# Host-side packing of the small parameter vectors and the gate up-projection, with the first activation loads reordered

A Trainium2 kernel in Tile, reviewed for correctness before it was run.

## The reference

~~~python
import jax, jax.numpy as jnp
from jax import lax
import numpy as np
D_MODEL = 1024
BATCH = 1
SEQ = 1024
DEPTH = 1
GRID_W = 64
CTX_LEN = 256
GLA_HEADS = 4
GLA_DK = D_MODEL // 2
GLA_DV = D_MODEL
GLA_HK = GLA_DK // GLA_HEADS
GLA_HV = GLA_DV // GLA_HEADS
GLA_RANK = 16
GLA_GATE_NORM = 16.0
GLA_CHUNK = 64
CONV_CH = D_MODEL
CONV_K = 3
N_EXPERTS = 16
EC_CAPACITY = 2
D_EXPERT = 2 * D_MODEL
N_MOD = 6
EPS = 1e-6
P_IN = 2 * GLA_DK + 2 * GLA_DV + 2 * GLA_RANK + 3 * CONV_CH + 2 * D_MODEL
kernel_name = "hybrid_gla_shortconv_ecmoe_dit"
def rms_norm(x, g):
    xf = x.astype(jnp.float32)
    y = xf * lax.rsqrt(jnp.mean(xf * xf, axis=-1, keepdims=True) + EPS)
    return (y * g.astype(jnp.float32)).astype(x.dtype)
def adaln(cond, w_ada, b_ada):
    mod = jax.nn.silu(cond) @ w_ada + b_ada
    return [m[:, None, :] for m in jnp.split(mod, N_MOD, axis=-1)]
def modulate(h, shift, scale):
    return h * (1.0 + scale) + shift
def to_heads(t, hd):
    return t.reshape(t.shape[0], t.shape[1], GLA_HEADS, hd).transpose(0, 2, 1, 3)
def project(h, w_in, w_a_up, b_a):
    z = h @ w_in
    offs = np.cumsum([GLA_DK, GLA_DK, GLA_DV, GLA_DV, GLA_RANK, GLA_RANK,
                      CONV_CH, CONV_CH, CONV_CH, D_MODEL])
    q, k, v, g, lr_f, lr_b, u, bg, cg, r_gla, r_conv = jnp.split(z, offs, axis=-1)
    la_f = jax.nn.log_sigmoid(lr_f @ w_a_up[0] + b_a[0]) / GLA_GATE_NORM
    la_b = jax.nn.log_sigmoid(lr_b @ w_a_up[1] + b_a[1]) / GLA_GATE_NORM
    q = to_heads(q * (GLA_HK ** -0.5), GLA_HK)
    return (q, to_heads(k, GLA_HK), to_heads(v, GLA_HV), g,
            to_heads(la_f, GLA_HK), to_heads(la_b, GLA_HK), u, bg, cg, r_gla, r_conv)
def gla_chunked(q, k, v, log_a, s0):
    bsz, h, n, _ = q.shape
    dv = v.shape[-1]
    nc = n // GLA_CHUNK
    rs = lambda t: t.astype(jnp.float32).reshape(bsz, h, nc, GLA_CHUNK, t.shape[-1])
    q, k, v, log_a = rs(q), rs(k), rs(v), rs(log_a)
    b = jnp.cumsum(log_a, axis=-2)
    b_last = b[..., -1:, :]
    q_in = q * jnp.exp(b)
    k_in = k * jnp.exp(-b)
    k_dec = k * jnp.exp(b_last - b)
    mask = jnp.tril(jnp.ones((GLA_CHUNK, GLA_CHUNK), dtype=bool))
    scores = jnp.where(mask, jnp.einsum('bhcld,bhcmd->bhclm', q_in, k_in), 0.0)
    o_intra = jnp.einsum('bhclm,bhcme->bhcle', scores, v)
    u = jnp.einsum('bhcld,bhcle->bhcde', k_dec, v)
    decay = jnp.exp(b_last[..., 0, :])
    def step(s, inp):
        dec_c, u_c = inp
        return dec_c[..., None] * s + u_c, s
    s_fin, s_prev = lax.scan(step, s0.astype(jnp.float32),
                             (jnp.moveaxis(decay, 2, 0), jnp.moveaxis(u, 2, 0)))
    s_prev = jnp.moveaxis(s_prev, 0, 2)
    o = o_intra + jnp.einsum('bhcld,bhcde->bhcle', q_in, s_prev)
    return o.reshape(bsz, h, n, dv), s_fin
def gla_final_state(k, v, log_a):
    k, v, log_a = k.astype(jnp.float32), v.astype(jnp.float32), log_a.astype(jnp.float32)
    b = jnp.cumsum(log_a, axis=2)
    return jnp.einsum('bhnd,bhne->bhde', k * jnp.exp(b[:, :, -1:, :] - b), v)
def centred_conv3(u, w):
    up = jnp.pad(u, [(0, 0)] * (u.ndim - 2) + [(1, 1), (0, 0)])
    return up[..., :-2, :] * w[0] + up[..., 1:-1, :] * w[1] + up[..., 2:, :] * w[2]
def flip_seq(t):
    return jnp.flip(t, axis=2)
def token_mixer(proj, grid_rows, s0_f, s0_b, gla_norm_g, gla_w_o, conv_w, conv_w_out, merge_w_out):
    q, k, v, g, la_f, la_b, u, bg, cg, r_gla, r_conv = proj
    bsz, n, _ = u.shape
    dt = u.dtype
    o_f, s_f = gla_chunked(q, k, v, la_f, s0_f)
    o_b, s_b = gla_chunked(flip_seq(q), flip_seq(k), flip_seq(v), flip_seq(la_b), s0_b)
    o = o_f + flip_seq(o_b)
    o = rms_norm(o, gla_norm_g).transpose(0, 2, 1, 3).reshape(bsz, n, GLA_DV).astype(dt)
    y_gla = (o * jax.nn.silu(g)) @ gla_w_o
    cu = cg * u
    if grid_rows is None:
        conv = centred_conv3(cu, conv_w)
    else:
        conv = centred_conv3(cu.reshape(bsz, grid_rows, GRID_W, CONV_CH), conv_w).reshape(bsz, n, CONV_CH)
    y_conv = (bg * conv) @ conv_w_out
    merged = jax.nn.sigmoid(r_gla) * y_gla + jax.nn.sigmoid(r_conv) * y_conv
    return merged @ merge_w_out, s_f, s_b
def context_states(proj):
    _, k, v, _, la_f, la_b = proj[:6]
    s_f = gla_final_state(k, v, la_f)
    s_b = gla_final_state(flip_seq(k), flip_seq(v), flip_seq(la_b))
    return s_f, s_b
def expert_choice_ffn(h, w_router, w_gate, w_up, w_down):
    bsz, n, d = h.shape
    cap = EC_CAPACITY * n // N_EXPERTS
    aff = jax.nn.softmax((h @ w_router).astype(jnp.float32), axis=-1)
    gates, idx = lax.top_k(jnp.swapaxes(aff, 1, 2), cap)
    xe = jax.vmap(lambda hb, ib: hb[ib])(h, idx)
    hid = jax.nn.silu(jnp.einsum('becd,edf->becf', xe, w_gate)) * jnp.einsum('becd,edf->becf', xe, w_up)
    ye = jnp.einsum('becf,efd->becd', hid, w_down) * gates[..., None].astype(h.dtype)
    return jax.vmap(lambda yb, ib: jnp.zeros((n, d), yb.dtype).at[ib.reshape(-1)].add(yb.reshape(-1, d)))(ye, idx)
def setup_inputs(seed: int = 0) -> dict:
    key = jax.random.key(seed)
    ks = jax.random.split(key, 21)
    D = D_MODEL
    def nrm(k, shape, s):
        return jax.random.normal(k, shape, jnp.float32) * s
    return {
        "x": nrm(ks[0], (BATCH, SEQ, D), 1.0),
        "c": nrm(ks[1], (BATCH, D), 1.0),
        "ctx": nrm(ks[2], (BATCH, CTX_LEN, D), 1.0),
        "c_ctx": nrm(ks[3], (D,), 1.0),
        "w_ada": nrm(ks[4], (DEPTH, D, N_MOD * D), 0.5 * D ** -0.5),
        "b_ada": nrm(ks[5], (DEPTH, N_MOD * D), 0.01),
        "norm1_g": 1.0 + nrm(ks[6], (DEPTH, D), 0.05),
        "norm2_g": 1.0 + nrm(ks[7], (DEPTH, D), 0.05),
        "w_in": nrm(ks[8], (DEPTH, D, P_IN), D ** -0.5),
        "gla_w_a_up": nrm(ks[9], (DEPTH, 2, GLA_RANK, GLA_DK), GLA_RANK ** -0.5),
        "gla_b_a": nrm(ks[10], (DEPTH, 2, GLA_DK), 0.1),
        "gla_norm_g": 1.0 + nrm(ks[11], (DEPTH, GLA_HV), 0.05),
        "gla_w_o": nrm(ks[12], (DEPTH, GLA_DV, D), GLA_DV ** -0.5),
        "conv_w": nrm(ks[13], (DEPTH, CONV_K, CONV_CH), CONV_K ** -0.5),
        "conv_w_out": nrm(ks[14], (DEPTH, CONV_CH, D), CONV_CH ** -0.5),
        "merge_w_out": nrm(ks[15], (DEPTH, D, D), D ** -0.5),
        "router_w": nrm(ks[16], (DEPTH, D, N_EXPERTS), D ** -0.5),
        "exp_w_gate": nrm(ks[17], (DEPTH, N_EXPERTS, D, D_EXPERT), D ** -0.5),
        "exp_w_up": nrm(ks[18], (DEPTH, N_EXPERTS, D, D_EXPERT), D ** -0.5),
        "exp_w_down": nrm(ks[19], (DEPTH, N_EXPERTS, D_EXPERT, D), D_EXPERT ** -0.5),
        "final_g": 1.0 + nrm(ks[20], (D,), 0.05),
    }
def reference(x, c, ctx, c_ctx, w_ada, b_ada, norm1_g, norm2_g, w_in, gla_w_a_up, gla_b_a,
              gla_norm_g, gla_w_o, conv_w, conv_w_out, merge_w_out, router_w,
              exp_w_gate, exp_w_up, exp_w_down, final_g):
    bsz, n, _ = x.shape
    rows = n // GRID_W
    c_ctx_b = jnp.broadcast_to(c_ctx, c.shape)
    for i in range(DEPTH):
        sh1, sc1, gt1, sh2, sc2, gt2 = adaln(c, w_ada[i], b_ada[i])
        csh1, csc1, cgt1, csh2, csc2, cgt2 = adaln(c_ctx_b, w_ada[i], b_ada[i])
        mixer_w = (gla_norm_g[i], gla_w_o[i], conv_w[i], conv_w_out[i], merge_w_out[i])
        hc = modulate(rms_norm(ctx, norm1_g[i]), csh1, csc1)
        pc = project(hc, w_in[i], gla_w_a_up[i], gla_b_a[i])
        if i < DEPTH - 1:
            zero_state = jnp.zeros((bsz, GLA_HEADS, GLA_HK, GLA_HV), jnp.float32)
            yc, s_f, s_b = token_mixer(pc, None, zero_state, zero_state, *mixer_w)
        else:
            s_f, s_b = context_states(pc)
        h = modulate(rms_norm(x, norm1_g[i]), sh1, sc1)
        y, _, _ = token_mixer(project(h, w_in[i], gla_w_a_up[i], gla_b_a[i]), rows, s_f, s_b, *mixer_w)
        x = x + gt1 * y
        h = modulate(rms_norm(x, norm2_g[i]), sh2, sc2)
        x = x + gt2 * expert_choice_ffn(h, router_w[i], exp_w_gate[i], exp_w_up[i], exp_w_down[i])
        if i < DEPTH - 1:
            ctx = ctx + cgt1 * yc
            hc = modulate(rms_norm(ctx, norm2_g[i]), csh2, csc2)
            ctx = ctx + cgt2 * expert_choice_ffn(hc, router_w[i], exp_w_gate[i], exp_w_up[i], exp_w_down[i])
    return rms_norm(x, final_g)
_drawn_inputs = setup_inputs
def setup_inputs(seed=0):
    import zlib
    import numpy as np
    out = dict(_drawn_inputs(seed))
    spreads = {}
    factors = {'ctx': 5.584,
     'c_ctx': 8.0,
     'b_ada': 5.036,
     'norm2_g': 4.853,
     'gla_w_a_up': 2.853,
     'gla_b_a': 8.0,
     'gla_norm_g': 8.0}
    for name, (base, spread) in spreads.items():
        noise = np.random.default_rng([zlib.crc32(name.encode()), seed]).standard_normal(out[name].shape)
        drawn = base * np.exp(spread * noise) if base else spread * noise
        out[name] = __import__('jax').numpy.asarray(drawn.astype(out[name].dtype))
    for name, factor in factors.items():
        out[name] = (out[name] * factor).astype(out[name].dtype)
    return out
~~~

## The kernel before

This version passed the check below.

Parts that the change does not touch are left out, as marked.

~~~python
from contextlib import ExitStack
import concourse.bass as bass
import concourse.tile as tile
from concourse import mybir
from concourse.masks import make_identity
from concourse._compat import with_exitstack
F32 = mybir.dt.float32
F32R = mybir.dt.float32r
I32 = mybir.dt.int32
U32 = mybir.dt.uint32
U8 = mybir.dt.uint8
BF16 = mybir.dt.bfloat16
AF = mybir.ActivationFunctionType
OP = mybir.AluOpType
AX = mybir.AxisListType
D = 1024
N = 1024
NCTX = 256
KT = 8
H = 4
DK = 128
DV = 256
C = 128
NCH = N // C
NE = 16
CAP = 128
DE = 2048
EPS = 1e-6
O_Q, O_K, O_V, O_G, O_LR, O_U, O_BG, O_CG, O_RG, O_RC = 0, 512, 1024, 2048, 3072, 3104, 4128, 5152, 6176, 7200
@with_exitstack
def block_kernel(ctx: ExitStack, tc, x, c, cx, c_ctx, w_ada, b_ada, norm1_g, norm2_g, w_in, w_a_up, b_a,
                 gla_norm_g, gla_w_o, conv_w, conv_w_out, merge_w_out, router_w,
                 w_gate, w_up, w_down, final_g, out):
    nc = tc.nc
    V, S, G, T = nc.vector, nc.scalar, nc.gpsimd, nc.tensor
    x, cx, out = x[0], cx[0], out[0]
    w_ada, w_in, w_a_up, gla_w_o = w_ada[0], w_in[0], w_a_up[0], gla_w_o[0]
    conv_w_out, merge_w_out, router_w = conv_w_out[0], merge_w_out[0], router_w[0]
    w_gate, w_up, w_down = w_gate[0], w_up[0], w_down[0]
    def open_pool(name, side="left", bufs=1):
        cm = tc.tile_pool(name=name, bufs=bufs, side=side, reuse_waits="tile")
        return cm, cm.__enter__()
    def close(cm):
        cm.__exit__(None, None, None)
    dram = ctx.enter_context(tc.tile_pool(name="dram", bufs=1, space=bass.MemoryType.DRAM))
    psum = ctx.enter_context(tc.tile_pool(name="psum", bufs=8, space=bass.MemoryType.PSUM))
    const = ctx.enter_context(tc.tile_pool(name="const", bufs=1))
    const.tile([128, 40], F32, name="pad")
    top = ctx.enter_context(tc.tile_pool(name="top", bufs=1, side="right"))
    top.tile([128, 56], F32, name="pad")
    small = ctx.enter_context(tc.tile_pool(name="small", bufs=2))
    xpool = ctx.enter_context(tc.tile_pool(name="xp", bufs=8))
    wp, wts = open_pool("wts")
    nx = [0]
    def X(name, dt=F32R):
        i = nx[0] % 8
        nx[0] += 1
        return xpool.tile([128, 2048], dt, name=name, tag="X" if i > 1 else "X2", bufs=6 if i > 1 else 2)
    def ps(name="ps"):
        return psum.tile([128, 512], F32, name=name, tag="ps")
    def split(hi, lo, src):
        S.copy(hi, src)
        V.tensor_sub(lo, src, hi.bitcast(F32))
# ... lines 64 to 106 left out
    WRAW, WHL = 3, 3
    def w_load(u):
        src, nk, cols, scale = u
        raw = wts.tile([128, 1024], F32, name="wraw", tag="wraw", bufs=WRAW)
        nc.sync.dma_start(raw.rearrange("p (k c) -> p k c", k=nk), src.rearrange("(k p) c -> p k c", p=128))
        return raw
    def w_halve(u, raw):
# ... lines 114 to 117 left out
        hi = wts.tile([128, 1024], F32R, name="whi", tag="whi", bufs=WHL)
        lo = wts.tile([128, 1024], F32R, name="wlo", tag="wlo", bufs=WHL)
# ... lines 120 to 137 left out
    for k in range(KT):
        units.append((w_in[k * 128:(k + 1) * 128, O_V:O_V + 1024], 1, 1024, None))
    for h in range(H):
        uz(w_in[:, O_K + h * DK:O_K + (h + 1) * DK])
    for h in range(H):
        um(w_in[:, O_V + h * DV:O_V + (h + 1) * DV])
        uz(w_in[:, O_Q + h * DK:O_Q + (h + 1) * DK], "dve" if h == 0 else None)
        uz(w_in[:, O_K + h * DK:O_K + (h + 1) * DK], "dve" if h == 0 else None)
        for j in range(4):
            b_ = O_RG if h < 2 else O_RC
            j = 4 * (h % 2) + j
            uz(w_in[:, b_ + j * 128:b_ + (j + 1) * 128])
    for j in range(2):
        uz(w_in[:, O_U + j * 128:O_U + (j + 1) * 128])
    BASE = len(units)
    for j in range(8):
        uz(conv_w_out[:, j * 128:(j + 1) * 128])
    for f in range(2):
        for j in range(8):
            uz(gla_w_o[:, j * 128:(j + 1) * 128], lambda k: vcol("gn", k % 2))
    ws = Stream(units, w_load, w_halve, WRAW, 1)
    ws.limit = BASE
    def get_m():
        a, b = ws.get(2), ws.get(2)
        return lambda k: (a if k < 4 else b)(k % 4)
    mhalf = const.tile([128, 8], F32, name="mhalf")
    V.memset(mhalf, -0.5)
    def rstd_of(dst, ssq, n, cols, eng=None):
        a = small.tile([128, cols], F32, name="rs_a", tag="rs_a", bufs=4)
        r = small.tile([128, cols], F32, name="rs_r", tag="rs_r", bufs=4)
        t = small.tile([128, cols], F32, name="rs_t", tag="rs_t", bufs=4)
        eng = eng or V
        eng.tensor_scalar(a, ssq, 1.0 / n, EPS, op0=OP.mult, op1=OP.add)
        G.tensor_tensor(r, a, mhalf[:, :cols], op=OP.pow)
        eng.tensor_mul(t, r, r)
        eng.tensor_mul(t, t, a)
        eng.tensor_scalar(t, t, -0.5, 1.5, op0=OP.mult, op1=OP.add)
        eng.tensor_mul(dst, r, t)
    ident = const.tile([128, 128], F32, name="ident")
    make_identity(nc, ident)
    ones = const.tile([128, 128], F32, name="ones")
    V.memset(ones, 1.0)
    jm = small.tile([128, 2, 128], I32, name="jm", bufs=1)
    G.iota(jm, pattern=[[0, 2], [1, 128]], base=0, channel_multiplier=-1)
    maskf = const.tile([128, 256], U8, name="maskf")
    maskb = const.tile([128, 256], U8, name="maskb")
    V.tensor_scalar(maskf, jm.rearrange("p a b -> p (a b)"), 0, None, op0=OP.is_ge)
    V.tensor_scalar(maskb, jm.rearrange("p a b -> p (a b)"), 0, None, op0=OP.is_le)
    vrow = small.tile([128, 128], F32, name="vrow", bufs=1)
    V.memset(vrow, 0.0)
    r0 = 0
    VO = {}
    for nm, ap in (("c", c.rearrange("a (r q) -> (a r) q", q=128)), ("cctx", c_ctx.rearrange("(r q) -> r q", q=128)),
                   ("b_ada", b_ada[:, :2 * D].rearrange("a (r q) -> (a r) q", q=128)),
                   ("g1", norm1_g.rearrange("a (r q) -> (a r) q", q=128)),
                   ("g2", norm2_g.rearrange("a (r q) -> (a r) q", q=128)),
                   ("conv", conv_w.rearrange("a w (r q) -> (a w r) q", q=128)),
                   ("b_a", b_a.rearrange("a w (r q) -> (a w r) q", q=128)),
                   ("gn", gla_norm_g.rearrange("a (r q) -> (a r) q", q=128))):
        n = ap.shape[0]
        nc.scalar.dma_start(vrow[r0:r0 + n, :], ap)
        VO[nm] = r0
        r0 += n
    vps = ps()
    T.transpose(vps[:, :128], vrow, ident)
    vec = const.tile([128, 128], F32, name="vec")
    V.tensor_copy(vec, vps[:, :128])
    def vcol(nm, i=0, n=1):
        return vec[:, VO[nm] + i:VO[nm] + i + n]
    cS = const.tile([128, 2, KT], F32, name="cS")
    sg_ = small.tile([128, 2 * KT], F32, name="sg_")
    S.activation(sg_, vec[:, 0:16], AF.Exp, scale=-1.0)
    V.tensor_scalar(sg_, sg_, 1.0, None, op0=OP.add)
    V.reciprocal(sg_, sg_)
    V.tensor_mul(cS.rearrange("p a b -> p (a b)"), sg_, vec[:, 0:16])
    gp, gpool = open_pool("gp", "right")
    gpool.tile([128, 56], F32, name="pad")
    hp, gw = open_pool("gw", "right")
    hpool = gw
    GB = 15
    def g4(name, dt=F32):
        return gw.tile([128, N], dt, name=name, tag="g4", bufs=GB)
    def g2(name, dt=F32):
        return gw.tile([128, 512], dt, name=name, tag="g2", bufs=5)
    q4 = g4
    def load_into(xt, src, t):
        nc.sync.dma_start(xt, src[t * 128:(t + 1) * 128, :])
        return xt
    def load_rows(src, t0, n):
        return [load_into(q4("xt"), src, t0 + t) for t in range(n)]
    def norm_rows(xs):
        for xt in xs:
            sq = gw.tile([128, D], BF16, name="sq", tag="g2", bufs=5)
            ssq = small.tile([128, 1], F32, name="ssq_h", tag="ssq_h")
            S.activation(sq, xt, AF.Square, accum_out=ssq)
            rs = small.tile([128, 1], F32, name="rs_h", tag="rs_h")
            rstd_of(rs, ssq, D, 1)
            V.tensor_scalar(xt, xt, rs, None, op0=OP.mult)
    def transposed(xs, k, p, o):
        for t, xt in enumerate(xs):
            T.transpose(p[:, o + t * 128:o + (t + 1) * 128], xt[:, k * 128:(k + 1) * 128], ident)
    def modulated(p, k, cond, hi, lo):
        w = hi.shape[1]
        y = g2("yt")
        g, b = G1[:, k, cond:cond + 1], mod[:, k, cond:cond + 1]
        if k % 2:
            V.tensor_scalar(y[:, :w], p, g, b, op0=OP.mult, op1=OP.add)
        else:
            S.activation(y[:, :w], p, AF.Identity, bias=b, scale=g)
        split(hi, lo, y[:, :w])
        return y
    y_d = dram.tile([8, 128, N], F32, name="y_d")
    xc = load_rows(cx, 0, 2)
    pairs = []
    def load_pair():
        j = len(pairs)
        t = X("adaw", F32)
        t3 = t.rearrange("p (k c) -> p k c", k=8)
        for b in range(2):
            nc.sync.dma_start(t3[:, :, b * 128:(b + 1) * 128],
                              w_ada[:, b * D + j * 128:b * D + (j + 1) * 128].rearrange("(k p) c -> p k c", p=128))
        pairs.append(t3)
    load_pair()
    lrraw = hpool.tile([128, KT, 32], F32, name="lrraw")
    nc.sync.dma_start(lrraw, w_in[:, O_LR:O_LR + 32].rearrange("(k p) c -> p k c", p=128))
    ws.fill(1)
    load_pair()
    ws.fill(2)
    war = q4("war")
    G.memset(war, 0.0)
    for d in range(2):
        for s in range(3):
            nc.scalar.dma_start(war[32 * s + 16 * d:32 * s + 16 * d + 16, d * 512:(d + 1) * 512], w_a_up[d])
    smask = gpool.tile([128, N + 1], BF16, name="smask")
    G.memset(smask, 1.0)
    G.memset(smask[:, 0:N + 1:C], 0.0)
    AFZ = [gpool.tile([128, 256], F32, name=f"az{d}") for d in range(2)]
    for d in range(2):
        G.memset(AFZ[d], 0.0)
    mod = const.tile([128, 16, 2], F32, name="mod")
    G1 = const.tile([128, KT, 2], F32, name="G1")
    cS32 = hpool.tile([128, KT, 32], F32, name="cS32")
    G.memset(cS32, 0.0)
    V.tensor_copy(cS32[:, :, 0:2], cS.rearrange("p a k -> p k a"))
    def ada_mm(j):
        p = ps()
        for k in range(KT):
            q = 32 * (k % 4)
            T.matmul(p[q:q + 32, :256], cS32[:, k], pairs[j][:, k], start=(k < 4), stop=(k >= 4))
        a = hpool.tile([128, 256], F32, name="ada", tag="A", bufs=2)
        V.tensor_copy(a, p[:, :256])
        return a
    def ada_cols(j, a):
        p = ps()
        for b in range(2):
            T.transpose(p[:, b * 128:(b + 1) * 128], a[:, b * 128:(b + 1) * 128], ident)
        t = small.tile([128, 2, 2], F32, name="adat", tag="adat")
        V.tensor_reduce(t, p[:, :256].rearrange("p (b q c) -> p b c q", b=2, q=4)[:, :, 0:2, :], axis=AX.X, op=OP.add)
        V.tensor_tensor(mod[:, j:16:8, :], t, vec[:, VO["b_ada"] + j:VO["b_ada"] + 16:8, None].to_broadcast([128, 2, 2]),
                        op=OP.add)
        V.tensor_scalar(G1[:, j, :], mod[:, 8 + j, :], 1.0, vcol("g1", j), op0=OP.add, op1=OP.mult)
    def split_lr():
        for t, eng in ((lrh, 0), (lrl, 1)):
# ... lines 301 to 307 left out
                    V.tensor_tensor(t4[:, k], lrraw[:, k, None, :].to_broadcast([128, 4, 32]), h4[:, k].bitcast(F32),
                                    op=OP.subtract)
    hcX = [(q4("hch", F32R), q4("hcl", F32R)) for g in range(2)]
    hcT = [tuple(a[:, (k % 4) * 256:(k % 4 + 1) * 256] for a in hcX[k // 4]) for k in range(KT)]
    def ctx_in(k):
        p = ps()
        transposed(xc, k, p, 0)
        modulated(p[:, :NCTX], k, 1, *hcT[k])
    ada_cols(0, ada_mm(0))
    norm_rows(xc)
    lrh = g4("lrh", F32R)
    lrl = g4("lrl", F32R)
    split_lr()
    ctx_in(0)
    wa = gpool.tile([96, 2, 512], F32R, name="wa")
    wah = q4("wah", F32R)
    wa_ = wa.rearrange("p a b -> p (a b)")
    S.copy(wa_[0:64], war[0:64])
    S.copy(wah[64:96], war[64:96])
    V.tensor_sub(wa_[64:96], war[64:96], wah[64:96].bitcast(F32))
    xl, xl2 = [], []
    pv = [[ps() for hf in range(2)] for t in range(2)]
    plr = ps()
    for j in range(KT):
        if j + 2 < KT:
            load_pair()
        if 1 <= j < 5:
            xl += load_rows(x, j - 1, 1)
        if j in (5, 6):
            xl2.append(load_into(war if j == 5 else wah.bitcast(F32), x, j - 1))
        if j >= 4:
            norm_rows(xl[j - 4:j - 3])
        if j + 1 < KT:
            a = ada_mm(j + 1)
        w = ws.get()
        for t in range(2):
            st = (hcT[j][0][:, t * 128:(t + 1) * 128], hcT[j][1][:, t * 128:(t + 1) * 128])
            for hf in range(2):
                wh, wl = w(0)
                mm3(pv[t][hf], st, (wh[:, hf * 512:(hf + 1) * 512], wl[:, hf * 512:(hf + 1) * 512]), j == 0, j == KT - 1)
            if t == 0 and j + 1 < KT:
                ada_cols(j + 1, a)
        mm3(plr[:, :NCTX], (lrh[:, j * 128:(j + 1) * 128], lrl[:, j * 128:(j + 1) * 128]), hcT[j], j == 0, j == KT - 1)
        if j + 1 < KT:
            ctx_in(j + 1)
    def lr_out(p, w, dst):
        S.copy(dst[0:32], p[0:32, :w])
        S.copy(dst[64:96], p[64:96, :w])
        th = g2("lr_t", F32R)
        S.copy(th[32:64, :w], p[32:64, :w])
        V.tensor_sub(dst[32:64], p[32:64, :w], th[32:64, :w].bitcast(F32))
    def low_rank(src, w, dst):
        p = ps()
        for k in range(KT):
            mm3(p[:, :w], (lrh[:, k * 128:(k + 1) * 128], lrl[:, k * 128:(k + 1) * 128]), src(k), k == 0, k == KT - 1)
        lr_out(p, w, dst)
    def decay_mm(lr, d, h, p):
        T.matmul(p, wa[:, d, h * 128:(h + 1) * 128], lr, start=True, stop=True)
    def decay_in(a, m, p, d, h):
        bcol = vcol("b_a", 4 * d + h)
        S.activation(a, p, AF.Abs, bias=bcol)
        V.tensor_scalar(m, p, bcol, 0.0, op0=OP.add, op1=OP.min)
    def after(e):
        o1 = small.tile([128, 1], F32, name="o1", tag="o1")
# ... lines 372 to 378 left out
    lrc = hpool.tile([96, NCTX], F32R, name="lrc")
    SCX = gpool.tile([128, 2, H, DV], F32, name="SCX")
    one_n = ones[:, 0:1].to_broadcast([128, NCTX])
    ea = xl[2:4]
    ema = SCX.rearrange("p d h e -> p d (h e)")
    def ctx_decay():
# ... lines 385 to 406 left out
        for d in range(2):
            last = NCTX - 1 if d == 0 else 0
            bl = small.tile([128, H], F32, name="bl", tag="bl")
# ... lines 410 to 423 left out
    for t in range(2):
        xl2.append(load_into(xc[t], x, 6 + t))
    hT = [None] * 8
    hX = [(X(f"hTh{q}"), X(f"hTl{q}")) for q in range(4)]
# ... lines 428 to 430 left out
    def latent_half(xs, f):
        for k in range(KT):
# ... lines 433 to 436 left out
            yield
    lh = latent_half(xl, 0)
    pks = []
    for h in range(H):
# ... lines 441 to 446 left out
        drain(lh, 2)
        norm_rows(xl2[h:h + 1])
    vcx.append(value_out(1, xl[1]))
    def ctx_states():
        for h in range(H):
            pt = ps()
            for d in range(2):
                for t in range(2):
                    T.transpose(pt[:, (2 * d + t) * 128:(2 * d + t + 1) * 128],
                                ea[d][:, h * 256 + t * 128:h * 256 + (t + 1) * 128], ident)
            kd = g2("kdc")
            S.copy(kd, pt)
            yield
# ... lines 460 to 466 left out
    lrx = gpool.tile([96, N], F32R, name="lrx")
    cs_ = ctx_states()
    lh = latent_half(xl2, 1)
    drain(cd, 1)
    low_rank(lambda k: hs(k, 0, 512), 512, lrx[:, 0:512])
# ... lines 472 to 483 left out
    wv = get_m()
    vt = [xl[0], None]
    value_block(wv, vt, 0)
    drain(lh, 3)
# ... lines 488 to 492 left out
    og_d = dram.tile([8, 128, N], F32, name="og_d")
    sig_d = dram.tile([2, 8, 128, N], F32, name="sig_d")
    MID, LAST = (C // 2 - 1, C // 2), (C - 1, 0)
    def head_decay(h, E, RC, S0):
# ... lines 497 to 508 left out
        for d in range(2):
# ... lines 510 to 516 left out
            r = small.tile([128, NCH + 1], F32, name="rc", tag=f"rc{d}")
# ... lines 518 to 535 left out
    def head_start(h, RC, S0):
        for d in range(2):
            r = RC[d]
            s0 = gw.tile([128, DV], F32, name="s0", tag="sf" if d == 0 else "s0b", bufs=4 if d == 0 else 1)
            V.tensor_scalar(s0, SCX[:, d, h, :], r[:, NCH:], None, op0=OP.mult)
            S0.append(s0)
    def head_core(h, E, RC, S0, vtile, o, ssq):
# ... lines 543 to 555 left out
        def outer(kt, c_, p):
            T.matmul(p, kt[:, c_ * 128:(c_ + 1) * 128], vtile(c_), start=True, stop=True)
        def update(d, c_, p, s_in, s_out):
            V.scalar_tensor_tensor(s_out, s_in, RC[d][:, c_:c_ + 1], p, op0=OP.mult, op1=OP.add)
        kdb = decay_keys(1)
# ... lines 561 to 567 left out
        SB = [sb_[c_ // 4][:, (c_ % 4) * 256:(c_ % 4 + 1) * 256] for c_ in range(NCH - 1)] + [S0[1]]
        for g in ((7, 6), (5, 4), (3, 2), (1,)):
# ... lines 570 to 572 left out
            for i, c_ in enumerate(g):
                update(1, c_, p[:, i * 256:(i + 1) * 256], SB[c_], SB[c_ - 1])
            if g[0] == 5:
                yield
# ... lines 577 to 580 left out
        SF = [S0[0]]
        def scores(j2):
# ... lines 583 to 590 left out
            A = gw.tile([128, 256], F32, name="A", tag="A", bufs=2)
            V.tensor_add(A, AFZ[0], AFZ[1])
            return A
        def forward(j2):
# ... lines 595 to 598 left out
            for i, c_ in enumerate(cs):
                sn = gw.tile([128, DV], F32, name="sf", tag="sf", bufs=4)
                update(0, c_, p[:, i * 256:(i + 1) * 256], SF[c_], sn)
                SF.append(sn)
        A = scores(0)
        yield
        forward(0)
        for j2 in range(4):
# ... lines 607 to 617 left out
            for j in range(2):
                sq = gw.tile([128, DV], BF16, name="sqo", tag="sqo", bufs=1)
# ... lines 620 to 622 left out
            A = An
        yield
    def gate_block(which, j, f, w):
        p = ps()
        for i, _ in enumerate(products(p, [(w(k), hs(k, f * 512, (f + 1) * 512)) for k in range(KT)], 0, True, True)):
            if i == 11:
                yield
        sgm = g2("sgm")
        S.activation(sgm, p, AF.Sigmoid)
        nc.gpsimd.dma_start(sig_d[which, j, :, f * 512:(f + 1) * 512], sgm)
# ... lines 633 to 638 left out
    def og_store(h, o, f):
        for j in range(2):
            p = ps()
            for t in range(4):
                T.transpose(p[:, t * 128:(t + 1) * 128], o[f][:, t * 256 + j * 128:t * 256 + (j + 1) * 128], ident)
            st = g2("ogs")
            S.copy(st, p)
            nc.gpsimd.dma_start(og_d[2 * h + j, :, f * 512:(f + 1) * 512], st)
    def head_out(h, o, ssq):
        rs = small.tile([128, NCH], F32, name="rs_o", tag="rs_o")
# ... lines 649 to 659 left out
    mod_d = dram.tile([4, D], F32, name="mod_d")
    def later_modulation():
        n = 0
        for i in range(8):
            acc = g2("acc")
            c0 = 2 * D + i * 512
            for k in range(KT):
                raw = g2("raw2")
                nc.sync.dma_start(raw, w_ada[k * 128:(k + 1) * 128, c0:c0 + 512])
                yield
                if k == 0:
                    V.tensor_scalar(acc, raw, cS[:, 0, 0:1], None, op0=OP.mult)
                else:
                    V.scalar_tensor_tensor(acc, raw, cS[:, 0, k:k + 1], acc, op0=OP.mult, op1=OP.add)
            brow = g2("brow")[0:1]
            nc.sync.dma_start(brow, b_ada[:, c0:c0 + 512])
            yield
            p = ps()
# ... lines 678 to 682 left out
    for h in range(H):
# ... lines 684 to 717 left out
        ssq = small.tile([128, NCH], F32, name="ssq_o", tag="ssq_o")
# ... lines 719 to 741 left out
    def Y(name):
        return ypool.tile([128, 2048], F32R, name=name, tag="Y", bufs=8)
    def t2_(name):
        return cpool.tile([128, 512], F32, name=name, tag="t2", bufs=14)
    cv_d = dram.tile([8, 128, N], F32, name="cv_d")
    og2_d = dram.tile([8, 128, N], F32, name="og2_d")
    TT = {n: (Y(f"t{n}h"), Y(f"t{n}l")) for n in (1, 2, 3)}
# ... lines 749 to 776 left out
    def whole(*raw):
        hi = wts.tile([128, 1024], F32R, name="whi", tag="whi", bufs=WHL)
        lo = wts.tile([128, 1024], F32R, name="wlo", tag="wlo", bufs=WHL)
# ... lines 780 to 784 left out
    def pair_load(n):
        if n < len(PAIRS) and n not in raws:
            b_, jp = PAIRS[n]
            raws[n] = [w_load((w_in[:, b_ + j * 128:b_ + (j + 1) * 128], 8, 128, None)) for j in (2 * jp, 2 * jp + 1)]
    def weights_side(n, A):
        if n >= len(PAIRS):
# ... lines 791 to 794 left out
        s_ = cpool.tile([128, 1024], F32, name="s12", tag="s12", bufs=1)
# ... lines 796 to 804 left out
        w3 = cpool.tile([128, 2, 512], F32R, name="w3", tag="w3", bufs=1)
# ... lines 806 to 814 left out
    def pair(n, finish, t_first=False):
# ... lines 816 to 834 left out
        def keep(n_, p):
            later(lambda: t.update({n_: snap(p)}), -1)
        b1, b2, b3 = ps(), ps(), ps()
        if not t_first:
# ... lines 839 to 881 left out
    PAIRS = [(b_, jp) for jp in range(4) for b_ in (O_U, O_CG, O_BG)][1:] + [(O_G, jp) for jp in range(4)]
# ... lines 883 to 911 left out
    def fin_cg(jp):
        def finish(i, f, p, s_):
            j, u = 2 * jp + i, us[i, f]
            times(p, s_, u)
            cvt = t2_("cv")
            V.tensor_scalar(cvt, u, vcol("conv", 8 + j), None, op0=OP.mult)
            u3, c3 = u.rearrange("p (r w) -> p r w", w=64), cvt.rearrange("p (r w) -> p r w", w=64)
            V.scalar_tensor_tensor(c3[:, :, 1:], u3[:, :, :63], vcol("conv", j), c3[:, :, 1:], op0=OP.mult, op1=OP.add)
            V.scalar_tensor_tensor(c3[:, :, :63], u3[:, :, 1:], vcol("conv", 16 + j), c3[:, :, :63], op0=OP.mult, op1=OP.add)
            us[i, f] = cvt
        return finish
# ... lines 923 to 971 left out
    P_d = dram.tile([8, 128, N], F32, name="P_d")
# ... lines 973 to 997 left out
    gt1 = cpool.tile([128, D], F32, name="gt1", tag="s12", bufs=1)
# ... lines 999 to 1003 left out
    MW = {}
    def merge_weights(nb):
        for kk in range(2):
            hi, lo = X("mwh"), X("mwl")
            MW[nb, kk] = (hi, lo)
            for q in range(2):
                raw = wts.tile([128, 2, 512], F32, name="wraw", tag="wraw", bufs=WRAW)
                r_ = kk * 512 + q * 256
                nc.sync.dma_start(raw, merge_w_out[r_:r_ + 256, nb * 512:(nb + 1) * 512].rearrange("(k p) c -> p k c", p=128))
                V.tensor_tensor(raw, raw, gt1[:, None, nb * 512:(nb + 1) * 512].to_broadcast([128, 2, 512]), op=OP.mult)
                split(hi[:, q * 1024:(q + 1) * 1024], lo[:, q * 1024:(q + 1) * 1024], raw.rearrange("p a b -> p (a b)"))
# ... lines 1015 to 1037 left out
    RING = ER1 + 8 + 1 + 2
    er1, er1p = open_pool("er1")
    eunits = []
    DOWN = ((0, 0), (0, 1), (0, 2), (1, 0), (1, 1), (1, 2), (0, 3), (1, 3))
# ... lines 1042 to 1049 left out
    def ring():
# ... lines 1051 to 1053 left out
        if i < ER1:
            return er1p.tile([128, 2048], F32, name="eraw", tag="eraw", bufs=ER1)
        if i == RING - 1:
            return er2p.tile([128, 2048], F32, name="eraw3", tag="eraw3", bufs=1)
        if ER1 + 4 <= i < ER1 + 6:
            return xpool.tile([128, 2048], F32, name="eraw4", tag="X2", bufs=2)
        return ypool.tile([128, 2048], F32, name="eraw2", tag="Y", bufs=8)
# ... lines 1061 to 1068 left out
    def e_halve(u, raw):
        hi, lo = (xpool.tile([128, 2048], F32R, name=n, tag="X", bufs=6) for n in ("ewh", "ewl"))
# ... lines 1071 to 1082 left out
    SIDE = (7, 13)
    def side():
        return sp.tile([128, 2048], F32, name="side", tag="side", bufs=2)
# ... lines 1086 to 1090 left out
    rp.tile([128, 56], F32, name="pad")
    spc, sp = open_pool("sp", "right")
    mp, mpool = open_pool("mp", "right")
    jr = mpool.tile([128, 128], I32, name="jr", tag="sq2", bufs=1)
    G.iota(jr, pattern=[[1, 128]], base=0, channel_multiplier=-1)
    oneb = rp.tile([128, 128], BF16, name="oneb")
    V.memset(oneb, 1.0)
    trib = rp.tile([128, 128], BF16, name="trib")
    V.tensor_scalar(trib, jr, 0, -1.0, op0=OP.is_le, op1=OP.mult)
    seg = mpool.tile([128, 256], BF16, name="seg")
    V.memset(seg, 1.0)
    V.memset(seg[:, 0:256:8], 0.0)
    iot = mpool.tile([128, 128], I32, name="iot", tag="sq2", bufs=1)
    G.iota(iot, pattern=[[1, 128]], base=1, channel_multiplier=0)
    slots = rp.tile([128, 128], F32, name="slots")
    V.tensor_copy(slots, iot)
    pay = rp.tile([128, NE, 8, 5], BF16, name="pay")
    iop = mpool.tile([128, 2, NE, 8], I32, name="iop", tag="sq2", bufs=1)
# ... lines 1109 to 1112 left out
    x1_d = dram.tile([N, D], F32, name="x1_d")
    h2_d = dram.tile([N, D], F32, name="h2_d")
    mrow = mpool.tile([32, 128], F32, name="mrow", tag="x1T", bufs=1)
    nc.gpsimd.dma_start(mrow[0:24], mod_d[1:4, :].rearrange("a (r q) -> (a r) q", q=128))
    nc.gpsimd.dma_start(mrow[24:32], final_g.rearrange("(r q) -> r q", q=128))
    wr = mpool.tile([128, KT, NE], F32, name="wr")
    nc.gpsimd.dma_start(wr, router_w.rearrange("(k p) e -> p k e", p=128))
    xh = [None] * 8
    def x_load(*ts):
# ... lines 1122 to 1126 left out
        else:
            xh[ts[0]] = mpool.tile([128, D], F32, name="x1", tag="x1", bufs=1)
# ... lines 1129 to 1131 left out
    wr2 = mpool.tile([128, KT, 32], F32, name="wr2")
    G.memset(wr2, 0.0)
    br = rp.tile([128, NE], F32, name="br")
    AF_ = rp.tile([128, NE, 8], F32, name="aff")
    GROUPS = ((0, 1), (2, 3), (4, 5), (6,), (7,))
    afp = [mpool.tile([128, 32 * len(g)], F32, name=f"afp{i}") for i, g in enumerate(GROUPS)]
    for a in afp:
        G.memset(a, 0.0)
    mc = rp.tile([128, 32], F32, name="mc")
    g2c = rp.tile([128, KT], F32, name="g2c")
    def router_weights():
        p = ps()
        T.transpose(p[:, :32], mrow, ident[:32, :32])
        V.tensor_copy(mc, p[:, :32])
        V.scalar_tensor_tensor(g2c, mc[:, 8:16], 1.0, vcol("g2", 0, 8), op0=OP.add, op1=OP.mult)
        V.tensor_tensor(wr2[:, :, :NE], wr, g2c[:, :, None].to_broadcast([128, KT, NE]), op=OP.mult)
        shb = mpool.tile([128, KT, 128], F32, name="shb", tag="h2", bufs=2)
# ... lines 1149 to 1157 left out
    def finish_tile(t, xt):
        nc.gpsimd.dma_start(x1_d[t * 128:(t + 1) * 128, :], xt)
        sq = mpool.tile([128, D], BF16, name="sq2", tag="sq2", bufs=1)
        ssq = small.tile([128, 1], F32, name="ssq2", tag="ssq2")
        S.activation(sq, xt, AF.Square, accum_out=ssq)
        rs = small.tile([128, 1], F32, name="rs2", tag="rs2", bufs=4)
# ... lines 1164 to 1166 left out
        xT = mpool.tile([128, D], F32, name="x1T", tag="x1T", bufs=1)
# ... lines 1168 to 1174 left out
        h2 = mpool.tile([128, D], F32, name="h2", tag="h2", bufs=2)
# ... lines 1176 to 1182 left out
        la = mpool.tile([128, 128], F32, name="la", tag="la", bufs=2)
# ... lines 1184 to 1187 left out
        lg = small.tile([128, NE], F32, name="lg", tag="lg")
        V.tensor_reduce(lg, pl[:, :128].rearrange("p (g c) -> p c g", g=4)[:, :NE], axis=AX.X, op=OP.add)
        V.scalar_tensor_tensor(lg, lg, rs, br, op0=OP.mult, op1=OP.add)
        mx = small.tile([128, 1], F32, name="mx", tag="mx")
        V.tensor_reduce(mx, lg, axis=AX.X, op=OP.max, negate=True)
        sm = small.tile([128, 1], F32, name="sm", tag="sm")
# ... lines 1194 to 1204 left out
    def cleaned(v, h, tag, end=None):
        n, w = v.shape
        while h:
            o = mpool.tile([n, w], F32, name="bt", tag=(tag if h > 1 else end) or tag, bufs=2)
# ... lines 1209 to 1214 left out
    def merged(a, b, tag, end=None):
        n, w = a.shape
        m = min(2 * w, CAP)
        o = mpool.tile([n, m], F32, name="bt", tag=tag, bufs=2)
# ... lines 1219 to 1223 left out
    def group_sorted(i):
        w = afp[i].shape[1]
        a = mpool.tile([128, w], F32, name="sa", tag="sa", bufs=1)
        V.transpose(a, afp[i])
        v = mpool.tile([128, w], F32, name="sv", tag="sv", bufs=1)
# ... lines 1229 to 1234 left out
        for n in (64, 32):
            b = mpool.tile([n, v.shape[1]], F32, name="sb", tag="sb", bufs=1)
# ... lines 1237 to 1251 left out
    one_t = rp.tile([128, 1], F32, name="one_t")
# ... lines 1253 to 1296 left out
    tmin = mpool.tile([NE, CAP], F32, name="tmin")
    V.tensor_tensor(tmin, su["all"][:NE], su[len(GROUPS) - 1][:NE, ::-1], op=OP.max)
    tcol = mpool.tile([NE, 1], F32, name="tcol")
# ... lines 1300 to 1303 left out
    sel = mpool.tile([128, 2, NE, 8], BF16, name="sel")
    cum = mpool.tile([128, 2, NE, 8], BF16, name="cum")
# ... lines 1306 to 1314 left out
    slot = rp.tile([128, NE, 8], F32, name="slot")
    sl2 = mpool.tile([128, 128], F32, name="sl2")
# ... lines 1317 to 1333 left out
    def gather(e):
        oh = ep.tile([128, 8, CAP], BF16, name="oh", tag="oh", bufs=1)
# ... lines 1336 to 1342 left out
        ig = small.tile([128, 2], F32, name="ig", tag="ig", bufs=3)
        V.tensor_reduce(ig[:, 0:1], p[:, 0:2], axis=AX.X, op=OP.add)
        V.tensor_reduce(ig[:, 1:2], p[:, 2:5], axis=AX.X, op=OP.add)
        idc = small.tile([128, 1], U32, name="idc", tag="idc", bufs=3)
        V.tensor_copy(idc, ig[:, 0:1])
        xe = ep.tile([128, D], F32, name="xe", tag="xe", bufs=1)
        nc.gpsimd.indirect_dma_start(out=xe, out_offset=None, in_=h2_d[:, :],
                                     in_offset=bass.IndirectOffsetOnAxis(ap=idc[:, :1], axis=0))
        tok[e] = (idc, xe, ig[:, 1:2], ig[:, 0:1])
    tok, xT = {}, {}
    def expert_in(e, n=4):
        xe = tok[e][1]
        for g in range(0, KT, n):
# ... lines 1356 to 1359 left out
            if g == 0:
                hi = ep.tile([128, D], F32R, name="xeh", tag="xeh", bufs=1)
                lo = ep.tile([128, D], F32R, name="xel", tag="xel", bufs=1)
            y = ep.tile([128, 512], F32, name="xey", tag="sge", bufs=2)
# ... lines 1364 to 1370 left out
    one_g = rp.tile([128, 1], F32, name="one_g")
# ... lines 1372 to 1382 left out
    gt2 = ep.tile([128, D], F32, name="gt2")
    def spread(dst, c0):
        for n in range(2):
            dg = ep.tile([128, 4, 128], F32, name="dg", tag="oh", bufs=1)
# ... lines 1387 to 1397 left out
    NB = 24
# ... lines 1399 to 1403 left out
    def hidden(e, nb, st):
        sg = ep.tile([128, 512], F32, name="sge", tag="sge", bufs=2)
# ... lines 1406 to 1413 left out
        if nb % 2 == 0:
            st["hd"] = sp.tile([128, 2, 2, 512], F32R, name="hd", tag="side", bufs=2)
# ... lines 1416 to 1419 left out
    def expert_out(e, st):
        idc, gate = tok[e][0], tok[e][2]
        ye = ep.tile([128, D], F32, name="ye", tag="xe", bufs=1)
        V.scalar_tensor_tensor(ye[:, :512], st["pd", 0], gate, gt2[:, :512], op0=OP.mult, op1=OP.mult)
        yield
        V.scalar_tensor_tensor(ye[:, 512:], st["pd", 1], gate, gt2[:, 512:], op0=OP.mult, op1=OP.mult)
        nc.gpsimd.indirect_dma_start(out=x1_d[:, :], out_offset=bass.IndirectOffsetOnAxis(ap=idc[:, :1], axis=0), in_=ye,
                                     in_offset=None, compute_op=OP.add)
        if e == NE - 2:
            lt["xl"] = xl = ep.tile([128, D], F32, name="xl", tag="xe", bufs=1)
            nc.gpsimd.indirect_dma_start(out=xl, out_offset=None, in_=x1_d[:, :],
                                         in_offset=bass.IndirectOffsetOnAxis(ap=tok[e + 1][0][:, :1], axis=0))
        yield
    lt = {}
    ssq = small.tile([128, 8], F32, name="ssq3", bufs=1)
    ssl = small.tile([128, 2], F32, name="ssl", bufs=1)
    rs = small.tile([128, 8], F32, name="rs3", bufs=1)
# ... lines 1437 to 1446 left out
    def row_sum(t):
        sq = ep.tile([128, D], BF16, name="sq3", tag="oh", bufs=1)
# ... lines 1449 to 1454 left out
    def last_rows(n2, st):
        gate, xl, zl, fg = tok[NE - 1][2], lt["xl"], lt["zl"], lt["fg"]
        h = slice(n2 * 512, (n2 + 1) * 512)
        yl = ep.tile([128, 512], F32, name="yl", tag="sge", bufs=2)
        sq = ep.tile([128, 512], F32, name="sq4", tag="sge", bufs=2)
        V.scalar_tensor_tensor(yl, st["pd", n2], gate, gt2[:, h], op0=OP.mult, op1=OP.mult)
        V.tensor_tensor(xl[:, h], xl[:, h], yl, op=OP.add)
        S.activation(sq, xl[:, h], AF.Square, accum_out=ssl[:, n2:n2 + 1])
        V.tensor_tensor(zl[:, h], xl[:, h], fg[:, h], op=OP.mult)
    L = (NE - 1) * NB
    post[L + 1].append(rows)
# ... lines 1466 to 1469 left out
    with tc.manual_schedule(engines={mybir.EngineType.PE, mybir.EngineType.Activation, mybir.EngineType.DVE}):
        for g in range(NE * NB):
            e, b = divmod(g, NB)
            if b == 0:
# ... lines 1474 to 1477 left out
                if e + 1 < NE:
                    put(gather(e + 1), (post, g + 4), (pre, g + 6), (post, g + 7))
                    pre[g + 17].append(lambda e=e: lt.update(ei=expert_in(e + 1)))
                    for w_, b_ in ((pre, 17), (post, 17), (pre, 20), (post, 20)):
                        w_[g + b_].append(lambda: drain(lt["ei"], 1))
# ... lines 1483 to 1488 left out
            if b < 16:
                nb, r = divmod(b, 4)
                nm = "pu" if r > 1 else "pg", nb
                if r % 2 == 0:
                    st[nm] = ps()
                mmw(st[nm], [(xT[e](4 * (r % 2) + k), w(k)) for k in range(4)], 1, r % 2 == 0, r % 2 == 1)
            else:
                n2, kk = DOWN[b - 16]
                if kk == 0:
                    st["pd", n2] = ps()
                hi, lo = st["hd", kk]
                mmw(st["pd", n2], [((hi[:, k * 128:(k + 1) * 128], lo[:, k * 128:(k + 1) * 128]), w(k)) for k in range(4)],
                    1, kk == 0, kk == 3)
        last_rows(1, st)
    rl = small.tile([128, 1], F32, name="rl", bufs=1)
    V.tensor_add(ssl[:, 0:1], ssl[:, 0:1], ssl[:, 1:2])
    rstd_of(rl, ssl[:, 0:1], D, 1)
    zl = lt["zl"]
    V.tensor_scalar(zl[:, :512], zl[:, :512], rl, None, op0=OP.mult)
    S.activation(zl[:, 512:], zl[:, 512:], AF.Copy, scale=rl)
    nc.gpsimd.indirect_dma_start(out=out[:, :], out_offset=bass.IndirectOffsetOnAxis(ap=tok[NE - 1][0][:, :1], axis=0),
                                 in_=zl, in_offset=None)
    close(epc)
    close(er2c)
    close(spc)
    close(rpc)
    close(yp)
    close(er1)
_INS = ["x", "c", "ctx", "c_ctx", "w_ada", "b_ada", "norm1_g", "norm2_g", "w_in", "gla_w_a_up", "gla_b_a",
        "gla_norm_g", "gla_w_o", "conv_w", "conv_w_out", "merge_w_out", "router_w",
        "exp_w_gate", "exp_w_up", "exp_w_down", "final_g"]
def kernel(**inputs):
    import numpy as _np
    import concourse.bacc as _bacc
    from concourse.bass_utils import run_bass_kernel_spmd as _run
    nc = _bacc.Bacc("TRN2", target_bir_lowering=False, num_devices=1)
    arrays, args = {}, []
    for name in _INS:
        a = _np.ascontiguousarray(inputs[name])
        arrays[f"in_{name}_dram"] = a
        args.append(nc.dram_tensor(f"in_{name}_dram", a.shape, mybir.dt.from_np(a.dtype), kind="ExternalInput").ap())
    o = nc.dram_tensor("out_0_dram", (1, N, D), F32, kind="ExternalOutput").ap()
    with tile.TileContext(nc) as tc:
        block_kernel(tc, *args, o)
    r = _run(nc, [arrays], core_ids=[0])
    return r.results[0]["out_0_dram"]
~~~

## The change

The kernel used to gather eight small parameter vectors and six copies of the gate up-projection with many tiny DMAs on the scalar queue, after zero fills on VectorE and GpSimd. The host now builds one zero-padded 128×128 array and one 96×1024 array, so each is loaded with a single DMA. On the sync queue the first adaLN weight pair goes ahead of the context rows, and the latent rows load one trip later in the projection loop. This lets the early weights arrive sooner and shortens the start of the kernel.

~~~diff
--- before.py
+++ after.py
@@ -26,16 +26,16 @@
 CAP = 128
 DE = 2048
 EPS = 1e-6
 O_Q, O_K, O_V, O_G, O_LR, O_U, O_BG, O_CG, O_RG, O_RC = 0, 512, 1024, 2048, 3072, 3104, 4128, 5152, 6176, 7200
+VROWS = (("c", 8), ("cctx", 8), ("b_ada", 16), ("g1", 8), ("g2", 8), ("conv", 24), ("b_a", 8), ("gn", 2))
 @with_exitstack
-def block_kernel(ctx: ExitStack, tc, x, c, cx, c_ctx, w_ada, b_ada, norm1_g, norm2_g, w_in, w_a_up, b_a,
-                 gla_norm_g, gla_w_o, conv_w, conv_w_out, merge_w_out, router_w,
+def block_kernel(ctx: ExitStack, tc, x, cx, w_ada, b_ada, w_in, vrows, wa_up, gla_w_o, conv_w_out, merge_w_out, router_w,
                  w_gate, w_up, w_down, final_g, out):
     nc = tc.nc
     V, S, G, T = nc.vector, nc.scalar, nc.gpsimd, nc.tensor
     x, cx, out = x[0], cx[0], out[0]
-    w_ada, w_in, w_a_up, gla_w_o = w_ada[0], w_in[0], w_a_up[0], gla_w_o[0]
+    w_ada, w_in, gla_w_o = w_ada[0], w_in[0], gla_w_o[0]
     conv_w_out, merge_w_out, router_w = conv_w_out[0], merge_w_out[0], router_w[0]
     w_gate, w_up, w_down = w_gate[0], w_up[0], w_down[0]
     def open_pool(name, side="left", bufs=1):
         cm = tc.tile_pool(name=name, bufs=bufs, side=side, reuse_waits="tile")
@@ -183,20 +183,11 @@
     maskb = const.tile([128, 256], U8, name="maskb")
     V.tensor_scalar(maskf, jm.rearrange("p a b -> p (a b)"), 0, None, op0=OP.is_ge)
     V.tensor_scalar(maskb, jm.rearrange("p a b -> p (a b)"), 0, None, op0=OP.is_le)
     vrow = small.tile([128, 128], F32, name="vrow", bufs=1)
-    V.memset(vrow, 0.0)
-    r0 = 0
-    VO = {}
-    for nm, ap in (("c", c.rearrange("a (r q) -> (a r) q", q=128)), ("cctx", c_ctx.rearrange("(r q) -> r q", q=128)),
-                   ("b_ada", b_ada[:, :2 * D].rearrange("a (r q) -> (a r) q", q=128)),
-                   ("g1", norm1_g.rearrange("a (r q) -> (a r) q", q=128)),
-                   ("g2", norm2_g.rearrange("a (r q) -> (a r) q", q=128)),
-                   ("conv", conv_w.rearrange("a w (r q) -> (a w r) q", q=128)),
-                   ("b_a", b_a.rearrange("a w (r q) -> (a w r) q", q=128)),
-                   ("gn", gla_norm_g.rearrange("a (r q) -> (a r) q", q=128))):
-        n = ap.shape[0]
-        nc.scalar.dma_start(vrow[r0:r0 + n, :], ap)
+    nc.scalar.dma_start(vrow, vrows)
+    VO, r0 = {}, 0
+    for nm, n in VROWS:
         VO[nm] = r0
         r0 += n
     vps = ps()
     T.transpose(vps[:, :128], vrow, ident)
@@ -246,9 +237,8 @@
             S.activation(y[:, :w], p, AF.Identity, bias=b, scale=g)
         split(hi, lo, y[:, :w])
         return y
     y_d = dram.tile([8, 128, N], F32, name="y_d")
-    xc = load_rows(cx, 0, 2)
     pairs = []
     def load_pair():
         j = len(pairs)
         t = X("adaw", F32)
@@ -257,18 +247,16 @@
             nc.sync.dma_start(t3[:, :, b * 128:(b + 1) * 128],
                               w_ada[:, b * D + j * 128:b * D + (j + 1) * 128].rearrange("(k p) c -> p k c", p=128))
         pairs.append(t3)
     load_pair()
+    xc = load_rows(cx, 0, 2)
     lrraw = hpool.tile([128, KT, 32], F32, name="lrraw")
     nc.sync.dma_start(lrraw, w_in[:, O_LR:O_LR + 32].rearrange("(k p) c -> p k c", p=128))
     ws.fill(1)
     load_pair()
     ws.fill(2)
     war = q4("war")
-    G.memset(war, 0.0)
-    for d in range(2):
-        for s in range(3):
-            nc.scalar.dma_start(war[32 * s + 16 * d:32 * s + 16 * d + 16, d * 512:(d + 1) * 512], w_a_up[d])
+    nc.scalar.dma_start(war[0:96], wa_up)
     smask = gpool.tile([128, N + 1], BF16, name="smask")
     G.memset(smask, 1.0)
     G.memset(smask[:, 0:N + 1:C], 0.0)
     AFZ = [gpool.tile([128, 256], F32, name=f"az{d}") for d in range(2)]
@@ -330,12 +318,12 @@
     plr = ps()
     for j in range(KT):
         if j + 2 < KT:
             load_pair()
-        if 1 <= j < 5:
-            xl += load_rows(x, j - 1, 1)
-        if j in (5, 6):
-            xl2.append(load_into(war if j == 5 else wah.bitcast(F32), x, j - 1))
+        if 2 <= j < 6:
+            xl += load_rows(x, j - 2, 1)
+        if j in (6, 7):
+            xl2.append(load_into(war if j == 6 else wah.bitcast(F32), x, j - 2))
         if j >= 4:
             norm_rows(xl[j - 4:j - 3])
         if j + 1 < KT:
             a = ada_mm(j + 1)
@@ -1513,15 +1501,27 @@
     close(spc)
     close(rpc)
     close(yp)
     close(er1)
-_INS = ["x", "c", "ctx", "c_ctx", "w_ada", "b_ada", "norm1_g", "norm2_g", "w_in", "gla_w_a_up", "gla_b_a",
-        "gla_norm_g", "gla_w_o", "conv_w", "conv_w_out", "merge_w_out", "router_w",
+_INS = ["x", "ctx", "w_ada", "b_ada", "w_in", "vrows", "wa_up", "gla_w_o", "conv_w_out", "merge_w_out", "router_w",
         "exp_w_gate", "exp_w_up", "exp_w_down", "final_g"]
 def kernel(**inputs):
     import numpy as _np
     import concourse.bacc as _bacc
     from concourse.bass_utils import run_bass_kernel_spmd as _run
+    inputs = {n: _np.asarray(a) for n, a in inputs.items()}
+    vrows = _np.zeros((128, 128), _np.float32)
+    parts = [inputs["c"], inputs["c_ctx"], inputs["b_ada"][:, :2 * D], inputs["norm1_g"], inputs["norm2_g"],
+             inputs["conv_w"], inputs["gla_b_a"], inputs["gla_norm_g"]]
+    r = 0
+    for p_, (_, n) in zip(parts, VROWS):
+        vrows[r:r + n] = p_.reshape(n, 128)
+        r += n
+    wa_up = _np.zeros((96, 1024), _np.float32)
+    for d in range(2):
+        for s in range(3):
+            wa_up[32 * s + 16 * d:32 * s + 16 * d + 16, d * 512:(d + 1) * 512] = inputs["gla_w_a_up"][0, d]
+    inputs.update(vrows=vrows, wa_up=wa_up)
     nc = _bacc.Bacc("TRN2", target_bir_lowering=False, num_devices=1)
     arrays, args = {}, []
     for name in _INS:
         a = _np.ascontiguousarray(inputs[name])
~~~

## The check

The check is the build for the chip, then a run in the instruction-level simulator with its race detector on. The run must end, and the outputs must be finite and agree with the reference within bounds. The ways it can end:

A. it passes
B. a data race: two accesses to the same memory (SBUF, PSUM or DRAM) that nothing orders, a PSUM bank conflict among them
C. a semaphore race: a wait that different increments can meet, or an increment or clear that is not ordered with a wait and can change what the wait sees
D. deadlock or hang: instructions wait on each other for ever, whether the build finds the cycle, the simulator stops, or the run times out
E. NaN or inf turns up in an output or on the way
F. wrong values: finite, but they differ from the reference by more than the check allows
G. a read of memory that was never written or still holds another tile's data, or an access out of bounds
H. the build refuses the kernel: no space, an operand or instruction that the hardware rules do not allow, or a check of the builder such as low-precision accumulation
I. the chip stops the program with an error

## The review, before the run

**Argument order.** `_INS` now has 15 names: x, ctx, w_ada, b_ada, w_in, vrows, wa_up, gla_w_o, conv_w_out, merge_w_out, router_w, three expert weights and final_g. The signature has the same 15 in the same order, followed by `out`. The dropped names (`c`, `c_ctx`, `norm1_g`, `norm2_g`, `conv_w`, `b_a`, `gla_norm_g`, `w_a_up`) are read through `vec` or `wa` in all visible code. `b_ada` is kept because `later_modulation` reads it. A use of a dropped name in an omitted line would stop the build, but nothing points to one.

**vrows.** `VROWS` counts 8+8+16+8+8+24+8+2 = 82 rows, the sizes of the old rearranged views. The host reshape `(n, 128)` is row-major, as was `(a w r) q`, so conv row `w*8+r` and gate-bias row `4*d+h` stay in place. `vec[:, 0:16]` is still `c` followed by `c_ctx`. Rows 82 to 127 are zeros from the host, and `nc.scalar.dma_start(vrow, vrows)` writes all 128 partitions. The transpose therefore reads no unwritten byte without the old memset.

**wa_up.** The host loop uses the old destination slices, `32*s+16*d` rows and `d*512` columns, with `gla_w_a_up[0, d]` of shape (16, 512). The other blocks are zero, which keeps the two directions separate in the 96-row contraction.

**war without its memset.** This place deserves the least trust. Only `war[0:96]` is written, so partitions 96 to 127 start unwritten.
- The readers are `S.copy(wa_[0:64], war[0:64])`, `S.copy(wah[64:96], war[64:96])` and the subtraction on `[64:96]`. None goes past row 95.
- `wa` has 96 partitions, all written before `decay_mm`.
- The next use is `load_into(war ...)`, which fills all 128 partitions before `norm_rows(xl2[...])` reads them.
- `wah` was already partly written in the old code and is also refilled whole.

**Loop indices.**
- `2 <= j < 6` with `j - 2` loads x tiles 0, 1, 2, 3 at trips 2, 3, 4, 5.
- `norm_rows(xl[j - 4:j - 3])` uses tiles 0 to 3 at trips 4 to 7, so each is loaded two trips earlier and no slice is empty.
- `j in (6, 7)` loads tiles 4 and 5 into `war` and `wah`; the loop after it loads 6 and 7 into `xc`. The order of `xl2` is unchanged.
- `xl` has four entries before `ea = xl[2:4]`.

**Reuse in flight.** The loads into `war` and `wah` overwrite tiles whose readers precede the loop. Tile orders the write after those reads. The later trip only widens that gap. The `xc` reload still follows the last `ctx_in`.

**Slots.** Tag `g4` holds xc 2, war 1, hcX 4, lrh and lrl 2, wah 1 and xl 4, which is 14 of 15. The second hcX pair is first written at the end of trip 3. It now precedes `xl[2]` instead of following it, but nobody waits for a slot there. The eight `adaw` tiles still fill the 2+6 X slots in the same order. Moving `load_pair()` ahead of `xc` crosses tags only.

**Queues.** The moved sync DMAs depend only on work earlier in program order, so no cycle appears. Tile regenerates the semaphores for the smaller number of scalar DMAs. The Trainium skill's DMA page ("DMA: Bandwidth & Descriptors") bounds HWDGE descriptors at 65,535 per engine; 96 or 128 contiguous rows are far below that.

**Numerics.** `vec` and `wa` receive the same values as before, and every sum keeps its order. The expert choice sees the same scores.

**PSUM and SBUF sizes.** No tile shape, pool or bank use changes.

What remains is a new schedule exposing an old ordering gap, or a dropped name used in an omitted line.

Chances: A 92%, B 1.5%, C 1%, D 1.5%, E 0.5%, F 1%, G 1%, H 1%, I 0.5%.

Forecast: A

## The result

The version passed the check. It also gave the right result on a Trainium2 chip.

## Why

The code shows that the two packed arrays carry what the kernel loaded before and that the moved loads still stand before their readers; the passing run and the right result on the chip agree with that.

**Packed vectors.** `for p_, (_, n) in zip(parts, VROWS)` on the host and `for nm, n in VROWS` in the kernel walk one table. The host rows and the offsets in `VO` therefore agree as long as `parts` is listed in the table's order, and it is: c, c_ctx, b_ada, norm1, norm2, conv, b_a, gn. The counts 8, 8, 16, 8, 8, 24, 8 and 2 add to 82. `p_.reshape(n, 128)` is row-major, which matches the old `(a w r) q` views, so `vcol("b_a", 4 * d + h)` and `vcol("conv", 8 + j)` find the same numbers. Two 8-row entries of `parts` swapped would have passed every shape test and given the kernel wrong values (not run).

**Dropped zero fill of vrow.** The transpose reads all 128 rows of `vrow`, of which 82 carry data. The zeros that `V.memset` gave now come from `_np.zeros((128, 128), _np.float32)`, and `nc.scalar.dma_start(vrow, vrows)` writes every partition. An 82-row array loaded into `vrow[0:82]` would have left rows 82 to 127 unwritten, and the simulator fills such memory with NaN (not run).

**Dropped zero fill of war.** The load writes `war[0:96]` only, so the last 32 partitions stay unwritten. This is safe because the readers stop at row 95: `S.copy(wa_[0:64], war[0:64])`, `S.copy(wah[64:96], war[64:96])` and the subtraction over `[64:96]`. The tile's next use fills it whole through `load_into(war if j == 6 else wah.bitcast(F32), x, j - 2)`. A copy of all of `war` would have read unwritten memory (not run).

The zeros inside the 96 rows matter for the values. `decay_mm` contracts all 96 rows for either direction, so in the 512 columns of the direction being computed, the 16 rows of the other direction in each group of 32 must be zero. The host's `_np.zeros((96, 1024), _np.float32)` gives that, with the same destination slices as the old DMAs.

**Moved row loads.** Tiles `xl[0]` to `xl[3]` load at trips 2 to 5. `norm_rows(xl[j - 4:j - 3])` takes them at trips 4 to 7, so the lead fell from three trips to two and stayed positive. Conditions shifted past `norm_rows` would have given it an empty slice, which by itself raises no error in Python: the x tile would not be normalised there (not run). Trips 6 and 7 add x tiles 4 and 5 to `xl2`, and the loop after adds 6 and 7, so `xl2` keeps its order.

**Reuse in flight.** The loads at trips 6 and 7 write over `war` and `wah`. Their readers stand before the loop, and Tile orders a write after earlier reads of the same tile.

**Slots.** The printed users of `g4` up to the end of the loop come to 14 against `GB = 15`. The second `hcX` pair is first written at the end of trip 3, now ahead of `xl[2]` where it used to follow it. With a slot for each of these, the new order makes none of them wait for one.

**Not settled.** No run leaves out one part of the change, so no single guard was tested alone. Whether the start became faster is not shown.

## On a chip

A simulator pass does not show that real DMA timing leaves every load landed before its reader; here the right result on a Trainium2 chip agrees with the pass, though it is evidence only for the runs made. The Trainium skill's page "DMA: Bandwidth & Descriptors" says that only the full completion count of a DMA means that all its data has landed.

## The review in hindsight

The review forecast that the version passes, and it did. The deciding step was on `war`: it saw that only `war[0:96]` is written, listed the readers, and found that "None goes past row 95". That closed the one place where a removed memset left memory unwritten.

The second useful step was to count trips for the moved loads, "each is loaded two trips earlier and no slice is empty", instead of trusting that both conditions had been shifted alike.

One step is a little short. Its slot count, "14 of 15", covers the printed users of `g4` only and does not say so. The result does not contradict it.

## What to carry to other kernels

When a zero fill is removed because the host now packs the data, list every reader of the tile and compare its rows with the rows the new load writes; zeros that a matmul or transpose depends on must now come from the host array or from another write. When several small loads become one, check that the host's packing order, the offsets and the reshape order agree with each other and with the old loads. When a load moves to a later loop trip, count the trip of its first reader again and the tiles alive in its tag.
